# A change to a kernel

A Trainium2 kernel in raw Bass. Each change is traced through the code before it is run; then its result is given, and at the end why.

## The inputs

From the reference program:

~~~python
D_MODEL = 1024
BATCH = 1
SEQ = 512
DEPTH = 1
DEC_BATCH = 1
DEC_SEQ = 1024
PAST_LEN = 128
N_MEM = 256
GRID_W = 64
HEAD_DIM = 64
D_MIX = D_MODEL
D_SGU = D_MIX // 2
SGU_HEADS = D_SGU // HEAD_DIM
D_NA = D_MIX - D_SGU
NA_HEADS = D_NA // HEAD_DIM
D_IN = 2 * D_SGU + 3 * D_NA
CHUNK = 128
NA_KH_MAX = 8
NA_KW = 16
NA_QCOLS = 16
NA_KCOLS = 2 * NA_KW
N_COL_BLOCKS = GRID_W // NA_QCOLS
XA_HEADS = 4
XA_HEAD_DIM = 128
D_XA = XA_HEADS * XA_HEAD_DIM
N_GROUPS = 4
EXPERTS_PER_GROUP = 8
N_EXPERTS = N_GROUPS * EXPERTS_PER_GROUP
TOP_K_IN_GROUP = 2
D_EXPERT = 128
EPS = 1e-6
kernel_name = 'hymba_gmlp_natten_hmoe_encoder'
_drawn_inputs = setup_inputs
def setup_inputs(seed: int = 0) -> dict:
    key = jax.random.key(seed)
    ks = jax.random.split(key, 32)
    nrm = lambda k, shape, s: jax.random.normal(k, shape, jnp.float32) * s
    gain = lambda k, shape: 1.0 + 0.02 * jax.random.normal(k, shape, jnp.float32)
    L = DEPTH
    return {
        'x_prompt': nrm(ks[0], (BATCH, SEQ, D_MODEL), 1.0),
        'x_sample': nrm(ks[1], (DEC_BATCH, DEC_SEQ, D_MODEL), 1.0),
        'mem_prompt': nrm(ks[2], (BATCH, N_MEM, D_MODEL), 1.0),
        'mem_sample': nrm(ks[3], (DEC_BATCH, N_MEM, D_MODEL), 1.0),
        'g_mix': gain(ks[4], (L, D_MODEL)),
        'w_in': nrm(ks[5], (L, D_MODEL, D_IN), D_MODEL ** -0.5),
        'g_sgu_v': gain(ks[6], (L, D_SGU)),
        'sgu_w': nrm(ks[7], (L, SGU_HEADS, CHUNK, CHUNK), CHUNK ** -0.5),
        'sgu_b': 1.0 + nrm(ks[8], (L, SGU_HEADS, CHUNK), 0.02),
        'na_rpb': nrm(ks[9], (L, NA_HEADS, 2 * NA_KH_MAX - 1, 2 * NA_KW - 1), 0.1),
        'g_out_a': gain(ks[10], (L, D_SGU)),
        'g_out_b': gain(ks[11], (L, D_NA)),
        'w_out': nrm(ks[12], (L, D_MIX, D_MODEL), D_MIX ** -0.5),
        'g_xattn': gain(ks[13], (L, D_MODEL)),
        'g_mem': gain(ks[14], (L, D_MODEL)),
        'w_xq': nrm(ks[15], (L, D_MODEL, D_XA), D_MODEL ** -0.5),
        'w_xkv': nrm(ks[16], (L, D_MODEL, 2 * D_XA), D_MODEL ** -0.5),
        'w_xo': nrm(ks[17], (L, D_XA, D_MODEL), D_XA ** -0.5),
        'g_moe': gain(ks[18], (L, D_MODEL)),
        'w_router_group': nrm(ks[19], (L, D_MODEL, N_GROUPS), D_MODEL ** -0.5),
        'w_router_expert': nrm(ks[20], (L, D_MODEL, N_EXPERTS), D_MODEL ** -0.5),
        'w_exp_gate': nrm(ks[21], (L, N_EXPERTS, D_MODEL, D_EXPERT), D_MODEL ** -0.5),
        'w_exp_up': nrm(ks[22], (L, N_EXPERTS, D_MODEL, D_EXPERT), D_MODEL ** -0.5),
        'w_exp_down': nrm(ks[23], (L, N_EXPERTS, D_EXPERT, D_MODEL), D_EXPERT ** -0.5),
        'g_final': gain(ks[24], (D_MODEL,)),
    }
def setup_inputs(seed=0):
    import zlib
    import numpy as np
    out = dict(_drawn_inputs(seed))
    spreads = {}
    factors = {'g_sgu_v': 3.302,
     'sgu_b': 3.382,
     'g_out_a': 2.897,
     'g_out_b': 2.825,
     'g_xattn': 8.0,
     'g_mem': 5.429,
     'g_final': 8.114,
     'g_moe': 8.0}
    for name, (base, spread) in spreads.items():
        noise = np.random.default_rng([zlib.crc32(name.encode()), seed]).standard_normal(out[name].shape)
        drawn = base * np.exp(spread * noise) if base else spread * noise
        out[name] = __import__('jax').numpy.asarray(drawn.astype(out[name].dtype))
    for name, factor in factors.items():
        out[name] = (out[name] * factor).astype(out[name].dtype)
    return out
~~~

## The kernel

This version passes the check below. Parts that the changes do not touch are left out, as marked.

~~~python
import concourse.bass as bass
from concourse import mybir
from contextlib import ExitStack
F32 = mybir.dt.float32
F32R = mybir.dt.float32r
I32 = mybir.dt.int32
ALU = mybir.AluOpType
ACT = mybir.ActivationFunctionType
AX = mybir.AxisListType.X
P = 128
D = 1024
KT = D // P
SEQ_P, SEQ_S = 512, 1024
T = SEQ_P + SEQ_S
NT = T // P
CH = 512
NCH = T // CH
N_MEM = 256
HALF = 512
NH = 8
HD = 64
NPAIR = NH // 2
GW = 64
KC = 32
# ... lines 25 to 28 left out
KREL = 12
XH = 4
# ... lines 31 to 34 left out
MASKED = -1.0e30
NA_SCALE = HD ** -0.5
XA_SCALE = P ** -0.5
NA_GROUPS = [((0, 1), 4, False), ((0, 1), 0, False),
# ... lines 39 to 44 left out
def hymba_encoder(nc, a, y_prompt, y_sample):
    ctx = ExitStack()
    with ctx:
        def sem(name):
            return ctx.enter_context(nc.semaphore(name))
        def pair(name):
            return [sem(f"{name}_{j}") for j in range(2)]
        used = [0]
        def at(kb, *shape, dt=F32):
            used[0] += 1
            base = nc.sbuf_base + (-nc.sbuf_base) % 32
            return nc.alloc_sbuf_tensor_at(f"at_{kb}_{used[0]}".replace(".", "_"), [P, *shape], dt, offset=base + int(kb * 1024))[:]
        bank = [ctx.enter_context(nc.psum_tensor(f"bank{i}", [P, 512], F32)) for i in range(8)]
        def dram(name, shape, dt=F32):
            return nc.dram_tensor(name, shape, dt, kind="Internal").ap()
        y_mix = dram("y_mix", [T, 2 * HALF])
        v_att = dram("v_att", [T, HALF])
        rpb_pad = dram("rpb_pad", [NH * 15, 96])
        xn_moe = dram("xn_moe", [T, D])
        slot_tok = dram("slot_tok", [NBLK * P, 1], I32)
        y_exp = dram("y_exp", [NBLK * P, D])
        ident = at(192, P)
# ... lines 67 to 71 left out
        ms = small[:, 64:96]
        ms_eps = small[:, 96:128]
        rs = small[:, 128:160]
        na_st = small[:, 160:192]
        xa_st = small[:, 192:224]
# ... lines 77 to 84 stand in the diff
        sq_junk = at(186, HALF)
        sgu_nat = at(188, NH, P)
        sgu_wT = at(194, NH, P)
        gv_row = at(198, HALF)
        na_bias = at(96, NPAIR, 3, KREL, KC)
        na_bias_row = at(114, NPAIR, 3, KREL, KC)
        w_qk = [at(132 + 4 * j, KT, P) for j in range(2)]
        w_qk_hi = [at(kb, KT, P, dt=F32R) for kb in (140, 194)]
        w_qk_lo = [at(132 + 4 * j, KT, P, dt=F32R) for j in range(2)]
        xT_hi = at(0, KT, T, dt=F32R)
        xT_lo = at(48, KT, T, dt=F32R)
        bias_src = at(200, 3, 15, KC)
        pad_t = at(206, 96)
        qk = at(144, NH, T)
        vals = at(0, NKG * 4, HALF)
# ... lines 100 to 103 left out
        H = at(0, NT, D)
        w_out = [at(48 + 16 * n, KT, HALF) for n in range(2)]
        w_out_hi = [at(kb, KT, HALF, dt=F32R) for kb in (80, 128)]
        w_out_lo = [at(48 + 16 * n, KT, HALF, dt=F32R) for n in range(2)]
        y_cat = [at(96 + 4 * j, D) for j in range(2)]
        x_res = [at(104 + 4 * j, D) for j in range(2)]
        y_T = [at(112 + 4 * j, KT, P) for j in range(2)]
        y_hi = [at(176 + 4 * j, KT, P, dt=F32R) for j in range(2)]
        y_lo = [at(112 + 4 * j, KT, P, dt=F32R) for j in range(2)]
        yb_junk = at(198, HALF)
        mem_in = [at(120 + 4 * j, D) for j in range(2)]
        w_xkv = at(144, KT, D)
        mem_T = at(176, KT, 4 * P)
        k_mem = at(128, XH, 4 * P)
        v_mem = at(136, 4, HALF)
        hs = [at(194 + 4 * j, D) for j in range(2)]
        w_xq = at(80, KT, HALF)
        w_xo = at(144, XH, D)
        h_T = at(176, KT, CH)
# ... lines 123 to 126 left out
        r_T = [at(168 + 4 * j, KT, P) for j in range(2)]
        w_rt = at(202, KT, NG + NE)
# ... lines 129 to 148 left out
        before = at(182.5, P)
# ... lines 150 to 155 left out
        w_gu = [at(kb, 2, KT, FE) for kb in slots_kb]
        w_dn = [at(kb + 8, D) for kb in slots_kb]
        x_g = [at(144 + 4 * j, D) for j in range(2)]
        x_gT = [at(152 + 4 * j, KT, P) for j in range(2)]
# ... lines 160 to 162 left out
        y_st = [at(164 + 4 * j, D) for j in range(2)]
        y_g = [[at(144 + 8 * j + 4 * n, D) for n in range(2)] for j in range(2)]
        out_st = [at(160 + 4 * j, D) for j in range(2)]
        gf_row = at(172, D)
        blk = ctx.enter_context(nc.Block())
        w_in_here = [sem(f"w_in_here_{n}") for n in range(3)]
        consts_here = sem("consts_here")
        sgu_w_here = sem("sgu_w_here")
        x_here = pair("x_here")
        w_qk_here = pair("w_qk_here")
        pad_here, bias_here = sem("pad_here"), sem("bias_here")
        vals_here = [sem(f"vals_here_{n}") for n in range(NKG // 2)]
        v_stored, ya_stored = pair("v_stored"), pair("ya_stored")
        na_stored = pair("na_stored")
# ... lines 177 to 183 stand in the diff
                             "mix_bias", "ya_mul", "ya_sq", "ya_eps", "ya_rs", "yan_ready"))
        att_done, att_copied = sem("att_done"), sem("att_copied")
        qk_done, qk_evac_v, qk_evac_s = pair("qk_done"), pair("qk_evac_v"), pair("qk_evac_s")
        hi_made, lo_made = sem("hi_made"), sem("lo_made")
# ... lines 188 to 192 left out
        y_here, xr_here = pair("y_here"), pair("xr_here")
        yb_ready, yt_done = pair("yb_ready"), pair("yt_done")
        yT_evac, wo_done, h_added = sem("yT_evac"), sem("wo_done"), pair("h_added")
        mem_here = pair("mem_here")
        n_sq, n_eps, n_rs, n_ready, nt_done, nt_evac = (sem(n) for n in ("n_sq", "n_eps", "n_rs", "n_ready", "nt_done", "nt_evac"))
        xn_stored = pair("xn_stored")
# ... lines 199 to 206 left out
        xg_here = pair("xg_here")
        xgt_done, xgt_evac, gu_done, e_silu, e_act, et_done, et_evac, y_done, y_evac_s, y_evac_v = (
            sem(n) for n in ("xgt_done", "xgt_evac", "gu_done", "e_silu", "e_act", "et_done", "et_evac", "y_done", "y_evac_s", "y_evac_v"))
        y_sent, all_sent, unused_filled = pair("y_sent"), sem("all_sent"), sem("unused_filled")
        f_add, f_out = sem("f_add"), sem("f_out")
        yg_here, out_sent = pair("yg_here"), pair("out_sent")
# ... lines 213 to 223 left out
        for c in range(NCH):
            nxt = []
            if c + 1 < NCH:
                stages += [("T", norms.index(("h", TPC * (c + 1) + n))) for n in range(TPC)]
                nxt = [("q", c + 1, h) for h in range(XH)]
            stages += [("S", 8 * c + s) for s in range(4)]
            for s in range(8):
                if s < len(nxt):
                    stages.append(("mm", len(groups)))
                    groups.append(nxt[s])
# ... lines 234 to 272 left out
        def expert_blocks(eng, body):
            rounds = NE // RING
            for n in range(RING):
                body(n, n // 2, n, 0, False)
            with eng.Fori(1, rounds - 1) as r:
                for n in range(RING):
                    body(RING * r + n, RING // 2 * r + n // 2, n, r, False)
            for n in range(RING):
                r = rounds - 1
                body(RING * r + n, RING // 2 * r + n // 2, n, r, n == RING - 1)
        def overflow_blocks(eng, body):
            used = eng.value_load(over_n[0:1, 0:1], min_val=0, max_val=NOVER)
            with eng.Fori(0, NOVER // 4) as i:
                for n in range(4):
                    with eng.If(used > 4 * i + n):
                        body(NE + 4 * i + n, NE // 2 + 2 * i + n // 2, n, NE // RING + i)
# ... lines 289 to 302 stand in the diff
            dve.wait_ge(hi_made, place + 1)
            nc.vector.tensor_tensor(lo, x, hi.bitcast(F32), ALU.subtract).then_inc(lo_made, 1)
        def split_products(out, terms):
            for k, (w_hi, w_lo, x_hi, x_lo) in enumerate(terms):
                nc.tensor.matmul(out, w_hi, x_hi, start=(k == 0), stop=False)
                nc.tensor.matmul(out, w_lo, x_hi, start=False, stop=False)
                last = nc.tensor.matmul(out, w_hi, x_lo, start=False, stop=(k == len(terms) - 1))
            return last
        def first_then_loop(eng, n, body):
            body(0)
            with eng.Fori(1, n) as i:
                body(i)
        def tiles(eng, body, pairs=NT // 2):
            for j in range(2):
                body(0, j, False)
            with eng.Fori(1, pairs - 1) as i:
                for j in range(2):
# ... lines 320 to 325 stand in the diff
            def column(name):
                return a[name][0].rearrange("(k p) -> p k", p=P)
            sp.dma_start(sgu_nat, a["sgu_w"][0].rearrange("h p q -> p h q")).then_inc(sgu_w_here, 16)
            sp.dma_start(g_mix, column("g_mix"), allow_slow_non_contiguous=True).then_inc(consts_here, 16)
# ... lines 330 to 336 left out
            sp.dma_start(w_uvv[1], w_in[:, :, HALF:2 * HALF]).then_inc(w_in_here[1], 16)
            sp.dma_start(w_uvv[0], w_in[:, :, 0:HALF]).then_inc(w_in_here[0], 16)
            sp.dma_start(w_uvv[2], w_in[:, :, 4 * HALF:5 * HALF]).then_inc(w_in_here[2], 16)
            rpb = a["na_rpb"][0]
            sp.wait_ge(fill_made, 1)
            sp.dma_start(pad_t[0:NH * 15, 39:55], rpb.rearrange("h r c -> (h r) c")[:, 7:23]).then_inc(pad_here, 16)
            sp.wait_ge(pad_here, 16)
            sp.dma_start(rpb_pad, pad_t[0:NH * 15, :]).then_inc(pad_here, 16)
            sp.wait_ge(pad_here, 32)
            sp.wait_ge(fill_made, 2)
            pad = rpb_pad.rearrange("(h r) c -> h r c", r=15)
            spread = 0
            for qc in range(QC):
                dst = bias_src[qc:P:QC]
                for kind in range(3):
# ... lines 352 to 354 left out
                    elif kind == 2 and qc > 8:
                        d, s = dst[:, 2, :, QC:KC], rpb[:, :, 15 - qc:31 - qc]
                    else:
                        d, s = dst[:, kind], pad[:, :, start:start + KC]
# ... lines 359 to 378 stand in the diff
            for j in range(2):
                sp.wait_ge(v_stored[j], 16 * NT // 2)
                sp.wait_ge(qk_done[j], NH // 2)
# ... lines 382 to 385 left out
            for n in range(2):
                cols = a["w_out"][0][:, n * HALF:(n + 1) * HALF]
                sp.dma_start(w_out[n], cols.rearrange("(k p) n -> p k n", p=P)).then_inc(w_out_here, 16)
            def head_pair(hp):
                for g in range(NKG):
                    sp.wait_ge(o_evac, 4 * (NKG * hp + g + 1))
                    for half in range(2):
                        dst = y_mix[g * GTOK:(g + 1) * GTOK, bass.ds(HALF + (2 * hp + half) * HD, HD)]
                        sp.dma_start(dst.rearrange("(n q) d -> q n d", n=4),
                                     na_o[g % 2][half * HD:(half + 1) * HD]).then_inc(na_stored[g % 2], 16)
            first_then_loop(sp, NPAIR, head_pair)
# ... lines 397 to 399 left out
            def load_rows(i, j, x_rows):
                sp.wait_ge(yt_done[j], i)
                sp.dma_start(y_cat[j], y_mix[bass.ds((2 * i + j) * P, P)]).then_inc(y_here[j], 16)
# ... lines 403 to 415 left out
            with sp.Fori(2, NT // 2) as i:
                for j in range(2):
                    load_rows(i, j, a["x_sample"][0][bass.ds(i * GTOK - SEQ_P, GTOK)])
# ... lines 419 to 423 left out
            def load_expert(e, n, used):
                if used is not None:
                    sp.wait_ge(y_done, used)
                one = slice(e, e + 1) if isinstance(e, int) else bass.ds(e, 1)
# ... lines 428 to 435 left out
            for n in range(first_moe, len(norms)):
# ... lines 437 to 439 left out
                if t == TPC - 1:
                    sp.wait_ge(mm_done, n_groups["q", NCH - 1, XH - 1] + 1)
# ... lines 442 to 445 left out
            with sp.Fori(0, NE // RING - 1) as r:
# ... lines 447 to 449 left out
            def load_overflow(b, half, n, r):
                e = sp.value_load(over_e[0:1, bass.ds(b - NE, 1)], min_val=0, max_val=NE - 1)
# ... lines 452 to 465 left out
        def _(pool):
            xp, xsm = a["x_prompt"][0], a["x_sample"][0]
            for j in range(2):
                pool.dma_start(x_in[j], xp[j * P:(j + 1) * P]).then_inc(x_here[j], 16)
            pool.memset(neg_half, -0.5).then_inc(const_made, 1)
            pool.memset(eps, EPS).then_inc(const_made, 1)
            pool.memset(ident, 0.0).then_inc(ident_made, 1)
            pool.wait_ge(ident_made, 1)
            pool.affine_select(out=ident, in_=ident, compare_op=ALU.not_equal, fill=1.0, base=0,
                               pattern=[[-1, P]], channel_multiplier=1).then_inc(ident_made, 1)
            pool.wait_ge(const_made, 2)
            def rsqrt(col, squares, n_sq, eps_sem, n_eps, out_sem):
                pool.wait_ge(squares, n_sq)
                pool.tensor_tensor(ms_eps[:, col:col + 1], ms[:, col:col + 1], eps, ALU.add).then_inc(eps_sem, 1)
# ... lines 480 to 486 stand in the diff
            def tile_work(i, j, last, next_rows):
                t = 2 * i + j
                if j == 0:
# ... lines 490 to 500 left out
            pool.tensor_scalar(bias_src, bias_src, -1.0, 0.0, ALU.mult, ALU.add).then_inc(bias_neg, 1)
            with pool.Fori(1, NT // 2 - 1) as i:
                for j in range(2):
# ... lines 504 to 509 stand in the diff
                pool.memset(q_diag[j], 0.0).then_inc(diag_zero, 1)
            pool.wait_ge(diag_zero, 2)
            for j in range(2):
                pool.wait_ge(qk_evac_v[j], 2 * (NH // 2))
                pool.wait_ge(qk_evac_s[j], NH // 2)
# ... lines 515 to 521 left out
            first_then_loop(pool, NPAIR, head_pair)
            def rsqrt_pair(i, j):
                n = i + 1 + NT // 2
                rsqrt(j, x_sq[j], n, x_eps[j], n, x_rs[j])
            tiles(pool, lambda i, j, last: rsqrt_pair(i, j))
            for n in range(len(norms)):
                rsqrt(4 + n % 2, n_sq, n + 1, n_eps, n + 1, n_rs)
            pool.wait_ge(mm_done, n_groups["q", NCH - 1, XH - 1] + 1)
# ... lines 530 to 544 left out
            for k in range(2):
                for t in range(NT):
                    pool.indirect_dma_start(out=slot_tok, out_offset=bass.IndirectOffsetOnAxis(ap=slot[:, k, t:t + 1], axis=0),
# ... lines 548 to 553 left out
            def gather(rows, j):
                pool.indirect_dma_start(out=x_g[j], out_offset=None, in_=xn_moe,
                                        in_offset=bass.IndirectOffsetOnAxis(ap=rows, axis=0)).then_inc(xg_here[j], 16)
# ... lines 557 to 566 left out
            def gather_y(t):
                if t >= 2:
                    pool.wait_ge(f_add, 2 * (t - 1))
                for k in range(2):
                    pool.indirect_dma_start(out=y_g[t % 2][k], out_offset=None, in_=y_exp,
                                            in_offset=bass.IndirectOffsetOnAxis(ap=slot[:, k, t:t + 1], axis=0)).then_inc(yg_here[t % 2], 16)
# ... lines 573 to 575 left out
                    gather_y(t + 1)
                n = len(norms) + t
                rsqrt(4 + n % 2, n_sq, n + 1, n_eps, n + 1, n_rs)
        @blk.scalar
# ... lines 580 to 594 stand in the diff
                if not last:
                    square_x(*nxt)
                act.wait_ge(v_done, t + 1)
                act.wait_ge(vn_ready, t)
                nc.scalar.activation(v_g, bank[2][:], ACT.Gelu_apprx_tanh).then_inc(v_gelu, 1)
                act.wait_ge(v_gelu, t + 1)
                act.wait_ge(ya_sq, t)
                nc.scalar.activation(sq_junk, v_g, ACT.Square, scale=HALF ** -0.5,
                                     accum_out=ms[:, 2:3]).then_inc(v_sq, 1)
                act.wait_ge(u_done, t + 1)
# ... lines 605 to 611 stand in the diff
                act.wait_ge(att_copied, t + 1)
                act.dma_start(v_att[bass.ds(t * P, P)], v_st[j]).then_inc(v_stored[j], 16)
                act.wait_ge(ya_mul, t + 1)
                act.wait_ge(v_sq, t + 1)
                nc.scalar.activation(sq_junk, y_a, ACT.Square, scale=HALF ** -0.5,
                                     accum_out=ms[:, 3:4]).then_inc(ya_sq, 1)
                act.wait_ge(yan_ready, t + 1)
                for r in range(2):
                    dst = y_mix[bass.ds(i * GTOK, GTOK), 0:HALF].rearrange("(n r c) d -> n r c d", n=4, r=QROWS)
                    act.dma_start(dst[:, 2 * j + r], y_an[j][r * GW:(r + 1) * GW]).then_inc(ya_stored[j], 16)
            tiles(act, tile_work)
# ... lines 623 to 625 left out
            def split_w(i, j):
                act.wait_ge(w_qk_here[j], 16 * (i + 1))
                act.wait_ge(qk_done[j], i)
                make_hi(act, split_w_qk(i, j), w_qk_hi[j], w_qk[j])
            act.wait_ge(att_done, NT)
# ... lines 631 to 638 stand in the diff
                    nc.scalar.activation(qk[:, 2 * i + j, CH:2 * CH], bank[3 * j + 1][:], ACT.Copy).then_inc(qk_evac_s[j], 1)
                    if not last:
                        split_w(i + 1, j)
            channel_tiles(0)
            with act.Fori(1, NH // 2 - 1) as i:
                channel_tiles(i)
            channel_tiles(NH // 2 - 1, True)
            def head_pair(hp):
                base = NSTEP * hp
                def exps(s):
                    width = len(NA_GROUPS[s // 2][0]) * P
                    act.wait_ge(s_min, base + s + 1)
                    for n in range(2):
                        p = na_p[s % 2][:, n, 0:width]
                        nc.scalar.activation(p, p, ACT.Exp, bias=na_st[:, 2 * (s % 2) + n:2 * (s % 2) + n + 1], scale=-1.0,
                                             accum_out=na_st[:, 4 + 2 * (s % 2) + n:5 + 2 * (s % 2) + n]).then_inc(p_exp, 1)
                def evac_pT(s):
# ... lines 656 to 658 left out
                    nc.scalar.activation(na_pT[s % 2][:, 0, 0:width], bank[4][:, 0:width], ACT.Copy).then_inc(pt_evac_s, 1)
# ... lines 660 to 666 left out
            make_hi(act, split_w_out(0), w_out_hi[0], w_out[0])
            with act.Fori(1, NPAIR) as hp:
                head_pair(hp)
            def square_y(i, j):
                act.wait_ge(y_here[j], 16 * (i + 1))
                act.wait_ge(x_sq[1 - j], NT // 2 + i + j)
                nc.scalar.activation(yb_junk, y_cat[j][:, HALF:], ACT.Square, scale=HALF ** -0.5,
                                     accum_out=ms[:, j:j + 1]).then_inc(x_sq[j], 1)
            def split_y_tile(i, j):
                t = 2 * i + j
                act.wait_ge(yT_evac, 2 * (t + 1))
                make_hi(act, split_y(t), y_hi[j], y_T[j])
            square_y(0, 0)
# ... lines 680 to 691 stand in the diff
            def wait_source(eng, n):
                kind, t = norms[n]
                if kind == "mem":
                    eng.wait_ge(mem_here[n % 2], 16 * (n // 2 + 1))
                elif kind == "h":
                    eng.wait_ge(h_added[t % 2], 2 * (t // 2 + 1))
                else:
                    eng.wait_ge(mm_evac, n_groups["xo", t, 1] + 1)
            act.wait_ge(x_sq[1], NT)
            for what, n in order:
                if what == "pre":
# ... lines 703 to 708 left out
                    nc.scalar.activation(hs[n % 2], source(n), ACT.Square, scale=D ** -0.5,
                                         accum_out=ms[:, 4 + n % 2:5 + n % 2]).then_inc(n_sq, 1)
                elif what == "S":
# ... lines 712 to 714 left out
                    for h in range(2):
                        k = 2 * (n % 4) + h
                        nc.scalar.activation(p_x[n % 4][:, h], bank[6 + n % 2][:, h * N_MEM:(h + 1) * N_MEM], ACT.Exp,
                                             bias=xa_st[:, 8 + k:9 + k], scale=XA_SCALE,
                                             accum_out=xa_st[:, 16 + k:17 + k]).then_inc(px_exp, 1)
                elif what == "PT":
# ... lines 721 to 724 left out
                    nc.scalar.activation(pT_x[:, 2 * hp:2 * hp + 2, :, t * P:(t + 1) * P],
                                         bank[2 + n % 2][:].rearrange("p (h m t) -> p h m t", h=2, m=2), ACT.Copy).then_inc(ptx_evac, 1)
# ... lines 727 to 730 left out
            def expert(b, half, n, r, last=False):
# ... lines 732 to 735 left out
                nc.scalar.activation(y_st[n % 2][:, 0:HALF], bank[5][:], ACT.Copy).then_inc(y_evac_s, 1)
                act.wait_ge(y_evac_s, b + 1)
                act.wait_ge(y_evac_v, b + 1)
                act.dma_start(y_exp[bass.ds(b * P, P)], y_st[n % 2]).then_inc(y_sent[n % 2], 16)
# ... lines 740 to 746 left out
            nc.scalar.activation(xa_st[:, 0:1], xa_st[:, 0:1], ACT.Copy).then_inc(all_sent, 1)
            for t in range(NT):
# ... lines 749 to 751 left out
                n = len(norms) + t
                nc.scalar.activation(out_st[t % 2], H[:, t], ACT.Square, scale=D ** -0.5,
                                     accum_out=ms[:, 4 + n % 2:5 + n % 2]).then_inc(n_sq, 1)
        @blk.vector
# ... lines 756 to 762 stand in the diff
                nc.vector.tensor_copy(sgu_wT[:, 4 * n:4 * n + 4], bank[n][:].rearrange("p (h q) -> p h q", h=4)).then_inc(sgu_evac, 1)
# ... lines 764 to 780 stand in the diff
                if not last:
                    scale_x(*nxt)
                dve.wait_ge(v_rs, t + 1)
                dve.wait_ge(mix_done, t)
                nc.vector.scalar_tensor_tensor(v_n, v_g, rs[:, 2:3], gv_row, ALU.mult, ALU.mult).then_inc(vn_ready, 1)
                if not last:
                    evac_xT(*nxt)
                dve.wait_ge(mix_done, t + 1)
                dve.wait_ge(ya_mul, t)
                nc.vector.tensor_tensor(mixed.rearrange("p (h d) -> p h d", h=NH), bank[5][:].rearrange("p (h d) -> p h d", h=NH),
                                        sgu_b.unsqueeze(2).to_broadcast([P, NH, HD]), ALU.add).then_inc(mix_bias, 1)
# ... lines 792 to 794 left out
                nc.vector.tensor_tensor(y_a, mixed, u_g, ALU.mult).then_inc(ya_mul, 1)
                dve.wait_ge(ya_rs, t + 1)
                dve.wait_ge(ya_stored[j], 32 * i)
                nc.vector.tensor_scalar(y_an[j], y_a, rs[:, 3:4], None, ALU.mult).then_inc(yan_ready, 1)
            tiles(dve, tile_work)
            for j in range(2):
                dve.wait_ge(ya_stored[j], 16 * 2 * NT // 2)
                dve.wait_ge(v_stored[j], 16 * NT // 2)
            def split_w(i, j):
                make_lo(dve, split_w_qk(i, j), w_qk_lo[j], w_qk[j], w_qk_hi[j])
# ... lines 805 to 812 stand in the diff
                    for n in (0, 2):
                        nc.vector.tensor_copy(qk[:, 2 * i + j, n * CH:(n + 1) * CH], bank[3 * j + n][:]).then_inc(qk_evac_v[j], 1)
                    if not last:
                        split_w(i + 1, j)
            channel_tiles(0)
            with dve.Fori(1, NH // 2 - 1) as i:
                channel_tiles(i)
            channel_tiles(NH // 2 - 1, True)
            dve.wait_ge(bias_here, 16 * 3 * QC + 16 * 2 * NH * QROWS)
            def head_pair(hp):
                base = NSTEP * hp
                def scores(s):
                    keys, first, row_masked = NA_GROUPS[s // 2]
                    width = len(keys) * P
                    kind = s % 2
                    bias = (na_bias_row if row_masked else na_bias)[:, hp, kind:kind + 2, first:first + width // KC]
                    for n in range(2):
# ... lines 830 to 832 left out
                        nc.vector.scalar_tensor_tensor(
                            na_p[s % 2][:, n, 0:width].rearrange("p (r c) -> p r c", c=KC),
                            bank[2 * (s % 2) + n][:, 0:width].rearrange("p (r c) -> p r c", c=KC), -NA_SCALE,
                            bias[:, n], ALU.mult, ALU.add).then_inc(s_biased, 1)
# ... lines 837 to 846 left out
                def evac_o(s):
# ... lines 848 to 852 left out
                    for half in range(2):
# ... lines 854 to 856 left out
                        nc.vector.tensor_tensor(na_o[g % 2][rows, 2 * (s % 2):2 * (s % 2) + 2], o, r, ALU.mult).then_inc(o_evac, 1)
# ... lines 858 to 865 left out
            make_lo(dve, split_w_out(0), w_out_lo[0], w_out[0], w_out_hi[0])
            with dve.Fori(1, NPAIR) as hp:
                head_pair(hp)
            def scale_y(i, j):
                dve.wait_ge(x_rs[j], NT // 2 + i + 1)
                nc.vector.tensor_scalar(y_cat[j][:, HALF:], y_cat[j][:, HALF:], rs[:, j:j + 1], None, ALU.mult).then_inc(yb_ready[j], 1)
            def gain_evac(dst, n, gain, done):
                g = gain[:, 4 * n:4 * n + 4].unsqueeze(2).to_broadcast([P, 4, P])
                nc.vector.tensor_tensor(dst, bank[n][:].rearrange("p (k t) -> p k t", k=4), g, ALU.mult).then_inc(done, 1)
            def evac_yT(i, j):
                dve.wait_ge(yt_done[j], i + 1)
                dve.wait_ge(wo_done, 2 * i)
                for n in range(2):
# ... lines 879 to 901 stand in the diff
                    src = mem_in[n % 2] if norms[n][0] == "mem" else H[:, norms[n][1]]
                    nc.vector.tensor_scalar(hs[n % 2], src, rs[:, 4 + n % 2:5 + n % 2], None, ALU.mult).then_inc(n_ready, 1)
                elif what == "T":
# ... lines 905 to 918 left out
                elif what == "mm":
# ... lines 920 to 922 left out
                    if kind == "xo":
                        t, half = which
                        cols = slice(half * HALF, (half + 1) * HALF)
# ... lines 926 to 932 left out
                elif what == "S":
# ... lines 934 to 939 left out
                    nc.vector.tensor_scalar(xa_st[:, 8 + k:10 + k], xa_st[:, k:k + 2], -XA_SCALE, None, ALU.mult).then_inc(sx_neg, 1)
                elif what == "px":
# ... lines 942 to 946 left out
                    nc.vector.tensor_tensor(p_x[n % 4], p_x[n % 4], r, ALU.mult).then_inc(px_ready, 1)
            done = [0]
            def step(ins):
                done[0] += 1
                ins.then_inc(route, 1)
                dve.wait_ge(route, done[0])
            def over_tokens(v, n):
                return v.unsqueeze(2).to_broadcast([P, NT, n])
            def first_max(out, scores, peak, order_of, tmp, best):
                n = scores.shape[-1]
                step(nc.vector.tensor_tensor(tmp, scores, over_tokens(peak, n), ALU.is_equal))
                step(nc.vector.tensor_tensor(tmp, tmp, order_of.unsqueeze(1).to_broadcast([P, NT, n]), ALU.mult))
# ... lines 959 to 1029 left out
            def expert(b, half, n, r, ahead):
# ... lines 1031 to 1033 left out
                nc.vector.tensor_tensor(act_e[n % 2], silu_g, bank[2][:, FE:2 * FE], ALU.mult).then_inc(e_act, 1)
# ... lines 1035 to 1038 left out
                nc.vector.tensor_copy(y_st[n % 2][:, HALF:], bank[6][:]).then_inc(y_evac_v, 1)
# ... lines 1040 to 1046 left out
            def add_experts(t):
                dve.wait_ge(yg_here[t % 2], 32 * (t // 2 + 1))
                for k in range(2):
                    if k == 1:
                        dve.wait_ge(f_add, 2 * t + 1)
                    nc.vector.scalar_tensor_tensor(H[:, t], y_g[t % 2][k], gate[:, k, t:t + 1], H[:, t], ALU.mult, ALU.add).then_inc(f_add, 1)
            add_experts(0)
            for t in range(NT):
# ... lines 1055 to 1058 left out
                nc.vector.scalar_tensor_tensor(out_st[t % 2], H[:, t], rs[:, 4 + n % 2:5 + n % 2], gf_row, ALU.mult, ALU.mult).then_inc(f_out, 1)
        @blk.tensor
        def _(pe):
            def transposes(banks, src, blocks, done, waits=()):
                for s, w in waits:
                    pe.wait_ge(s, w)
                for k in range(blocks):
                    last = nc.tensor.transpose(banks[k // 4][:, (k % 4) * P:(k % 4 + 1) * P], src(k), ident)
                last.then_inc(done, 1)
            pe.wait_ge(ident_made, 2)
            pe.wait_ge(sgu_w_here, 16)
            for n in range(2):
                for h in range(4 * n, 4 * n + 4):
                    last = nc.tensor.transpose(bank[n][:, (h % 4) * P:(h % 4 + 1) * P], sgu_nat[:, h], ident)
                last.then_inc(sgu_t, 1)
            pe.wait_ge(sgu_evac, 2)
            def transpose_x(i, j):
# ... lines 1076 to 1104 stand in the diff
                    mm = nc.tensor.matmul(bank[5][:, h * HD:(h + 1) * HD], sgu_wT[:, h], v_n[:, h * HD:(h + 1) * HD],
# ... lines 1106 to 1113 stand in the diff
                for j in range(2):
                    pe.wait_ge(lo_made, split_w_qk(i, j) + 1)
                    pe.wait_ge(qk_evac_v[j], 2 * i)
# ... lines 1117 to 1122 stand in the diff
            first_then_loop(pe, NH // 2, channel_tiles)
            for j in range(2):
                pe.wait_ge(qk_evac_v[j], NH)
                pe.wait_ge(qk_evac_s[j], NH // 2)
            def head_pair(hp):
# ... lines 1128 to 1141 left out
                def transpose_p(s):
# ... lines 1143 to 1146 left out
                    for n in range(2):
                        for k in range(nk):
                            last = nc.tensor.transpose(bank[4 + n][:, k * P:(k + 1) * P], na_p[s % 2][:, n, k * P:(k + 1) * P], ident)
                    last.then_inc(pt_done, 1)
                def values(s):
# ... lines 1152 to 1157 left out
                    for n in range(2):
                        for k, kg in enumerate(keys):
                            last = nc.tensor.matmul(bank[6 + s % 2][:, n * P:(n + 1) * P], na_pT[s % 2][:, n, k * P:(k + 1) * P],
                                                    vals[:, 4 * kg + 2 * (s % 2) + n, bass.ds(hp * P, P)],
# ... lines 1162 to 1170 left out
            first_then_loop(pe, NPAIR, head_pair)
            for j in range(2):
                pe.wait_ge(na_stored[j], 16 * 2 * NPAIR * NKG // 2)
            def transpose_y(i, j):
                pe.wait_ge(yb_ready[j], i + 1)
                pe.wait_ge(yT_evac, 2 * (2 * i + j))
                for k in range(KT):
                    last = nc.tensor.transpose(bank[k // 4][:, (k % 4) * P:(k % 4 + 1) * P], y_cat[j][:, k * P:(k + 1) * P], ident)
                last.then_inc(yt_done[j], 1)
            transpose_y(0, 0)
            def out_tile(i, j, last):
                if j == 0:
                    transpose_y(i, 1)
                elif not last:
                    transpose_y(i + 1, 0)
                t = 2 * i + j
                pe.wait_ge(lo_made, split_y(t) + 1)
                pe.wait_ge(h_added[j], 2 * i)
                for n in range(2):
                    mm = split_products(bank[2 + 2 * j + n][:], [(y_hi[j][:, k], y_lo[j][:, k], w_out_hi[n][:, k], w_out_lo[n][:, k])
                                                                 for k in range(KT)])
                mm.then_inc(wo_done, 1)
# ... lines 1193 to 1262 left out
            pe.wait_ge(ptx_evac, 8 * NCH)
# ... lines 1264 to 1267 left out
            nc.tensor.transpose(bank[2][:, 0:NBLK], slot_rows_f[0:NBLK], ident[0:NBLK, 0:NBLK]).then_inc(rows_T, 1)
# ... lines 1269 to 1275 left out
            def expert(b, half, n, r, ahead):
# ... lines 1277 to 1284 left out
                nc.tensor.transpose(bank[4][:, 0:P], act_e[n % 2], ident).then_inc(et_done, 1)
# ... lines 1286 to 1315 left out
~~~

## The check

Each version is built for the chip and then run in the instruction-level simulator with its race detector on. The run must end, and the outputs must be finite and agree with the reference within bounds. A version can fail by a data race, a semaphore race, a deadlock, NaN or inf, wrong values, a read of memory that it has not written, or a refusal by the build. The simulator fills memory that was never written with NaN and refuses most reads of bytes that still belong to an earlier tile.

## Change 1, to the kernel above

~~~diff
--- before.py
+++ after.py
@@ -77,8 +77,10 @@
         w_uvv = [at(16 * n, KT, HALF) for n in range(3)]
         xT = at(48, KT, T)
         x_in = [at(144 + 4 * j, D) for j in range(2)]
-        xs = [at(152 + 4 * j, D) for j in range(2)]
-        xf = [at(160 + 4 * j, KT, P) for j in range(2)]
+        w_uvv_lo = [at(16 * n, KT, HALF, dt=F32R) for n in range(3)]
+        w_uvv_hi = [at(96 + 16 * n, KT, HALF, dt=F32R) for n in range(3)]
+        x_hi = [at(152 + 4 * j, KT, P, dt=F32R) for j in range(2)]
+        x_lo = [at(160 + 4 * j, KT, P, dt=F32R) for j in range(2)]
         v_g, v_n, u_g, mixed, y_a = (at(168 + 2 * n, HALF) for n in range(5))
         y_an = [at(178 + 2 * j, HALF) for j in range(2)]
         v_st = [at(182 + 2 * j, HALF) for j in range(2)]
@@ -177,7 +179,6 @@
         const_made, ident_made, fill_made, bias_neg = (sem(n) for n in ("const_made", "ident_made", "fill_made", "bias_neg"))
         x_sq, x_eps, x_rs, xs_ready, xt_done = (pair(n) for n in ("x_sq", "x_eps", "x_rs", "xs_ready", "xt_done"))
         xf_evac = sem("xf_evac")
-        xT_copied = pair("xT_copied")
         sgu_t, sgu_evac = sem("sgu_t"), sem("sgu_evac")
         v_done, u_done, v_gelu, u_gelu, v_sq, v_eps, v_rs, vn_ready, mix_done, mix_bias, ya_mul, ya_sq, ya_eps, ya_rs, yan_ready = (
             sem(n) for n in ("v_done", "u_done", "v_gelu", "u_gelu", "v_sq", "v_eps", "v_rs", "vn_ready", "mix_done",
@@ -289,14 +290,19 @@
         NSTEP = 2 * NKG
         def na_steps():
             return [(2 * g + n, g, (2 * n, 2 * n + 1)) for g in range(NKG) for n in range(2)]
+        W_UVV_PLACE = {1: 0, 0: 2, 2: 3}
+        def split_x(t):
+            return 1 if isinstance(t, int) and t == 0 else 3 + t
         def split_xT(n):
-            return n
+            return 3 + NT + (0 if n == 0 else n + 1)
         def split_w_qk(i, j):
-            return NCH + 2 * i + j
+            if isinstance(i, int) and i == 0 and j == 0:
+                return split_xT(0) + 1
+            return 3 + NT + NCH + 2 * i + j
         def split_w_out(n):
-            return NCH + NH + n
+            return 3 + NT + NCH + NH + n
         def split_y(t):
-            return NCH + NH + 2 + t
+            return 3 + NT + NCH + NH + 2 + t
         def make_hi(act, place, hi, x):
             nc.scalar.activation(hi, x, ACT.Copy).then_inc(hi_made, 1)
         def make_lo(dve, place, lo, x, hi):
@@ -320,6 +326,14 @@
                     body(i, j, False)
             for j in range(2):
                 body(pairs - 1, j, j == 1)
+        def out_tiles(eng, body):
+            for j in range(2):
+                body(0, j, False, False)
+            with eng.Fori(1, NT // 2 - 1) as i:
+                for j in range(2):
+                    body(i, j, False, False)
+            for j in range(2):
+                body(NT // 2 - 1, j, j == 1, True)
         @blk.sync
         def _(sp):
             w_in = a["w_in"][0].rearrange("(k p) n -> p k n", p=P)
@@ -359,20 +373,27 @@
                     sp.dma_start(d, s).then_inc(bias_here, 16)
                     spread += 16
             sp.wait_ge(bias_here, spread)
-            sp.wait_ge(bias_neg, 1)
-            sp.wait_ge(fill_made, 3)
-            for h in range(NH):
+            def channel_tiles(i):
+                for j in range(2):
+                    sp.wait_ge(qk_done[j], i)
+                    sp.dma_start(w_qk[j], w_in[:, :, bass.ds(2 * HALF + (2 * i + j) * P, P)]).then_inc(w_qk_here[j], 16)
+            def spread_bias(h):
                 for qr in range(QROWS):
                     p0 = (h % 2) * HD + qr * QC
                     src = bias_src[h * QC:(h + 1) * QC]
                     sp.dma_start(na_bias[p0:p0 + QC, h // 2], src[:, :, 3 - qr:15 - qr]).then_inc(bias_here, 16)
                     sp.dma_start(na_bias_row[p0:p0 + QC, h // 2, :, qr:qr + 8], src[:, :, 3:11]).then_inc(bias_here, 16)
-            def channel_tiles(i):
-                for j in range(2):
-                    sp.wait_ge(qk_done[j], i)
-                    sp.dma_start(w_qk[j], w_in[:, :, bass.ds(2 * HALF + (2 * i + j) * P, P)]).then_inc(w_qk_here[j], 16)
-            first_then_loop(sp, NH // 2, channel_tiles)
-            sp.wait_ge(fill_made, 4)
+            sp.wait_ge(att_done, NT)
+            channel_tiles(0)
+            sp.wait_ge(bias_neg, 2)
+            for h in range(NH // 2):
+                spread_bias(h)
+            channel_tiles(1)
+            for h in range(NH // 2, NH):
+                spread_bias(h)
+            with sp.Fori(2, NH // 2) as i:
+                channel_tiles(i)
+            sp.wait_ge(fill_made, 3)
             for b in range(NE, NBLK):
                 sp.dma_start(y_exp[b * P:(b + 1) * P].rearrange("p (a c) -> p a c", c=256),
                              zeros.unsqueeze(1).to_broadcast([P, D // 256, 256])).then_inc(unused_filled, 16)
@@ -480,7 +501,7 @@
                 pool.wait_ge(eps_sem, n_eps)
                 pool.tensor_tensor(rs[:, col:col + 1], ms_eps[:, col:col + 1], neg_half, ALU.pow).then_inc(out_sem, 1)
             def load_x(rows, i, j):
-                pool.wait_ge(xs_ready[j], i)
+                pool.wait_ge(xt_done[j], i)
                 pool.dma_start(x_in[j], rows).then_inc(x_here[j], 16)
             def norm_x(i, j):
                 rsqrt(j, x_sq[j], i + 1, x_eps[j], i + 1, x_rs[j])
@@ -504,6 +525,8 @@
                     tile_work(i, j, False, lambda j: xsm[bass.ds((2 * (i + 1) + j) * P - SEQ_P, P)])
             for j in range(2):
                 tile_work(NT // 2 - 1, j, j == 1, None)
+            pool.wait_ge(att_done, NT)
+            pool.memset(na_bias_row, -MASKED).then_inc(bias_neg, 1)
             for j in range(2):
                 pool.wait_ge(qk_done[j], NH // 2)
             for j in range(2):
@@ -580,15 +603,21 @@
         def _(act):
             def square_x(i, j):
                 act.wait_ge(x_here[j], 16 * (i + 1))
-                act.wait_ge(xt_done[j], i)
-                nc.scalar.activation(xs[j], x_in[j], ACT.Square, scale=D ** -0.5,
-                                     accum_out=ms[:, j:j + 1]).then_inc(x_sq[j], 1)
-            def copy_xT(i, j):
+                nc.scalar.activation(xT[:, :, bass.ds((2 * i + j) * P, P)], x_in[j].rearrange("p (k t) -> p k t", k=KT), ACT.Square,
+                                     scale=D ** -0.5, accum_out=ms[:, j:j + 1]).then_inc(x_sq[j], 1)
+            def split_w_in(n):
+                act.wait_ge(w_in_here[n], 16)
+                make_hi(act, W_UVV_PLACE[n], w_uvv_hi[n], w_uvv[n])
+            def split_x_tile(i, j):
                 t = 2 * i + j
                 act.wait_ge(xf_evac, 2 * (t + 1))
-                nc.scalar.activation(xT[:, :, bass.ds(t * P, P)], xf[j], ACT.Copy).then_inc(xT_copied[j], 1)
+                act.wait_ge(att_done, 2 * i)
+                make_hi(act, split_x(t), x_hi[j], xT[:, :, bass.ds(t * P, P)])
             square_x(0, 0)
-            copy_xT(0, 0)
+            split_w_in(1)
+            split_x_tile(0, 0)
+            split_w_in(0)
+            split_w_in(2)
             def tile_work(i, j, last):
                 t = 2 * i + j
                 nxt = (i, 1) if j == 0 else (i + 1, 0)
@@ -605,7 +634,7 @@
                 act.wait_ge(ya_mul, t)
                 nc.scalar.activation(u_g, bank[3][:], ACT.Gelu_apprx_tanh).then_inc(u_gelu, 1)
                 if not last:
-                    copy_xT(*nxt)
+                    split_x_tile(*nxt)
                 act.wait_ge(att_done, t + 1)
                 act.wait_ge(v_stored[j], 16 * i)
                 nc.scalar.activation(v_st[j], bank[4][:], ACT.Copy).then_inc(att_copied, 1)
@@ -631,8 +660,9 @@
             act.wait_ge(mix_done, NT)
             for n in range(NCH):
                 make_hi(act, split_xT(n), xT_hi[:, :, n * CH:(n + 1) * CH], xT[:, :, n * CH:(n + 1) * CH])
-            for j in range(2):
-                split_w(0, j)
+                if n == 0:
+                    split_w(0, 0)
+            split_w(0, 1)
             def channel_tiles(i, last=False):
                 for j in range(2):
                     act.wait_ge(qk_done[j], i + 1)
@@ -680,12 +710,13 @@
             act.wait_ge(pt_done, NPAIR * NSTEP)
             make_hi(act, split_w_out(1), w_out_hi[1], w_out[1])
             split_y_tile(0, 0)
-            def out_tile(i, j, last):
+            square_y(0, 1)
+            def out_tile(i, j, last, last_pair):
+                if not last_pair:
+                    square_y(i + 1, j)
                 if not last:
-                    nxt = (i, 1) if j == 0 else (i + 1, 0)
-                    square_y(*nxt)
-                    split_y_tile(*nxt)
-            tiles(act, out_tile)
+                    split_y_tile(*((i, 1) if j == 0 else (i + 1, 0)))
+            out_tiles(act, out_tile)
             def source(n):
                 kind, t = norms[n]
                 return mem_in[n % 2] if kind == "mem" else H[:, t]
@@ -756,7 +787,6 @@
         def _(dve):
             nc.vector.memset(pad_t, MASKED).then_inc(fill_made, 1)
             nc.vector.memset(bias_src, MASKED).then_inc(fill_made, 1)
-            nc.vector.memset(na_bias_row, -MASKED).then_inc(fill_made, 1)
             nc.vector.memset(zeros, 0.0).then_inc(fill_made, 1)
             for n in range(2):
                 dve.wait_ge(sgu_t, n + 1)
@@ -764,17 +794,23 @@
             dve.wait_ge(consts_here, 16 * 8)
             def scale_x(i, j):
                 dve.wait_ge(x_rs[j], i + 1)
-                nc.vector.tensor_scalar(xs[j], x_in[j], rs[:, j:j + 1], None, ALU.mult).then_inc(xs_ready[j], 1)
+                nc.vector.tensor_scalar(x_in[j], x_in[j], rs[:, j:j + 1], None, ALU.mult).then_inc(xs_ready[j], 1)
             def evac_xT(i, j):
                 dve.wait_ge(xt_done[j], i + 1)
-                dve.wait_ge(att_done, 2 * i)
-                dve.wait_ge(xT_copied[j], i)
+                t = 2 * i + j
                 for n in range(2):
                     g = g_mix[:, 4 * n:4 * n + 4].unsqueeze(2).to_broadcast([P, 4, P])
-                    nc.vector.tensor_tensor(xf[j][:, 4 * n:4 * n + 4], bank[n][:].rearrange("p (k t) -> p k t", k=4), g,
+                    nc.vector.tensor_tensor(xT[:, 4 * n:4 * n + 4, bass.ds(t * P, P)], bank[n][:].rearrange("p (k t) -> p k t", k=4), g,
                                             ALU.mult).then_inc(xf_evac, 1)
+                dve.wait_ge(att_done, 2 * i)
+                make_lo(dve, split_x(t), x_lo[j], xT[:, :, bass.ds(t * P, P)], x_hi[j])
+            def split_w_in(n):
+                make_lo(dve, W_UVV_PLACE[n], w_uvv_lo[n], w_uvv[n], w_uvv_hi[n])
             scale_x(0, 0)
+            split_w_in(1)
             evac_xT(0, 0)
+            split_w_in(0)
+            split_w_in(2)
             def tile_work(i, j, last):
                 t = 2 * i + j
                 nxt = (i, 1) if j == 0 else (i + 1, 0)
@@ -805,8 +841,9 @@
             for n in range(NCH):
                 c = slice(n * CH, (n + 1) * CH)
                 make_lo(dve, split_xT(n), xT_lo[:, :, c], xT[:, :, c], xT_hi[:, :, c])
-            for j in range(2):
-                split_w(0, j)
+                if n == 0:
+                    split_w(0, 0)
+            split_w(0, 1)
             def channel_tiles(i, last=False):
                 for j in range(2):
                     dve.wait_ge(qk_done[j], i + 1)
@@ -879,23 +916,25 @@
                     gain_evac(y_T[j][:, 4 * n:4 * n + 4], n, g_out, yT_evac)
             def split_y_tile(i, j):
                 make_lo(dve, split_y(2 * i + j), y_lo[j], y_T[j], y_hi[j])
-            scale_y(0, 0)
+            for j in range(2):
+                scale_y(0, j)
             evac_yT(0, 0)
             make_lo(dve, split_w_out(1), w_out_lo[1], w_out[1], w_out_hi[1])
             split_y_tile(0, 0)
-            def add_rows(i, j, last):
+            def add_rows(i, j, last, last_pair):
                 if not last:
                     nxt = (i, 1) if j == 0 else (i + 1, 0)
-                    scale_y(*nxt)
                     evac_yT(*nxt)
                     split_y_tile(*nxt)
+                if not last_pair:
+                    scale_y(i + 1, j)
                 t = 2 * i + j
                 dve.wait_ge(wo_done, t + 1)
                 dve.wait_ge(xr_here[j], 32 * (i + 1))
                 for n in range(2):
                     cols = slice(n * HALF, (n + 1) * HALF)
                     nc.vector.tensor_tensor(H[:, t, cols], bank[2 + 2 * j + n][:], x_res[j][:, cols], ALU.add).then_inc(h_added[j], 1)
-            tiles(dve, add_rows)
+            out_tiles(dve, add_rows)
             for what, n in order:
                 if what == "pre":
                     dve.wait_ge(n_rs, n + 1)
@@ -1076,29 +1115,30 @@
                 pe.wait_ge(xs_ready[j], i + 1)
                 pe.wait_ge(xf_evac, 2 * (2 * i + j))
                 for k in range(KT):
-                    last = nc.tensor.transpose(bank[k // 4][:, (k % 4) * P:(k % 4 + 1) * P], xs[j][:, k * P:(k + 1) * P], ident)
+                    last = nc.tensor.transpose(bank[k // 4][:, (k % 4) * P:(k % 4 + 1) * P], x_in[j][:, k * P:(k + 1) * P], ident)
                 last.then_inc(xt_done[j], 1)
-            def project(i, j, out, w, done):
-                for k in range(KT):
-                    last = nc.tensor.matmul(out[:], xf[j][:, k], w[:, k], start=(k == 0), stop=(k == KT - 1))
-                last.then_inc(done, 1)
+            def project(i, j, out, n, done):
+                split_products(out[:], [(x_hi[j][:, k], x_lo[j][:, k], w_uvv_hi[n][:, k], w_uvv_lo[n][:, k])
+                                        for k in range(KT)]).then_inc(done, 1)
             transpose_x(0, 0)
             def tile_work(i, j, last):
                 t = 2 * i + j
-                pe.wait_ge(xf_evac, 2 * (t + 1))
-                pe.wait_ge(w_in_here[1], 16)
+                first = isinstance(t, int) and t == 0
+                pe.wait_ge(lo_made, split_x(t) + 1)
                 pe.wait_ge(v_gelu, t)
-                project(i, j, bank[2], w_uvv[1], v_done)
-                pe.wait_ge(w_in_here[0], 16)
+                project(i, j, bank[2], 1, v_done)
+                if first:
+                    pe.wait_ge(lo_made, W_UVV_PLACE[0] + 1)
                 pe.wait_ge(u_gelu, t)
-                project(i, j, bank[3], w_uvv[0], u_done)
+                project(i, j, bank[3], 0, u_done)
                 if j == 0:
                     transpose_x(i, 1)
                 elif not last:
                     transpose_x(i + 1, 0)
-                pe.wait_ge(w_in_here[2], 16)
+                if first:
+                    pe.wait_ge(lo_made, W_UVV_PLACE[2] + 1)
                 pe.wait_ge(att_copied, t)
-                project(i, j, bank[4], w_uvv[2], att_done)
+                project(i, j, bank[4], 2, att_done)
                 pe.wait_ge(vn_ready, t + 1)
                 pe.wait_ge(mix_bias, t)
                 for h in range(NH):
@@ -1106,8 +1146,6 @@
                                           start=True, stop=True)
                 mm.then_inc(mix_done, 1)
             tiles(pe, tile_work)
-            for j in range(2):
-                pe.wait_ge(xT_copied[j], NT // 2)
             pe.wait_ge(mix_bias, NT)
             pe.wait_ge(att_copied, NT)
             def channel_tiles(i):
@@ -1117,6 +1155,8 @@
                     pe.wait_ge(qk_evac_s[j], i)
                     for n in range(NCH):
                         c = slice(n * CH, (n + 1) * CH)
+                        if isinstance(i, int) and i == 0 and j == 0:
+                            pe.wait_ge(lo_made, split_xT(n) + 1)
                         last = split_products(bank[3 * j + n][:], [(w_qk_hi[j][:, k], w_qk_lo[j][:, k], xT_hi[:, k, c], xT_lo[:, k, c])
                                                                    for k in range(KT)])
                     last.then_inc(qk_done[j], 1)
~~~

### Trace

1. The diff, in order.
 - Buffers: `xs` and `xf` go. `w_uvv_lo` lies over `w_uvv` (0–48 KiB), `w_uvv_hi` is at 96–144, `x_hi` at 152–160, `x_lo` at 160–168.
 - `xT_copied` goes, and the `hi_made`/`lo_made` places are renumbered.
 - `out_tiles` is added, with a `last_pair` flag.
 - SP: the `w_qk` loads and bias spread are reordered behind `att_done`. `bias_neg` is awaited at 2, `fill_made` at 3.
 - Pool: `load_x` waits on `xt_done`, and the `na_bias_row` memset moves here.
 - ACT: squares go into `xT`, weights and x tiles are split, and the first `w_qk` split moves. `square_y` runs a pair ahead.
 - DVE: scaling in place in `x_in`, evacuation straight into `xT`, lo parts, and `scale_y` moved ahead.
 - PE: three-term products for u, v and att, with waits per xT chunk.

2. Space in 96–144. Do new tiles meet live ones? `na_bias` is 4·3·12·32·4 = 18432 bytes, 96–114. `na_bias_row` is 114–132, `w_qk` 132–140 and `w_qk_hi[0]` 140–144. All four now lie over `w_uvv_hi`. SP has `sp.wait_ge(att_done, NT)` before the loads and the spread, and Pool has the same wait before its memset. ACT's write of `w_qk_hi[0]` also follows `att_done` at NT. The last att projection retires the last read of `w_uvv_hi`, since PE matmuls complete in order. This overlap is ordered.

3. Split places, with NT = 12 and NCH = 3. W1 takes 0, x tile 0 takes 1, W0 takes 2, W2 takes 3, and x tile t takes 3+t (4 to 14). Then xT 0 takes 15, w_qk(0,0) 16, xT 1 17, xT 2 18 and w_qk(0,1) 19. Next w_qk(1,0) is 20 and w_qk(3,1) is 25. w_out takes 26 and 27, and y tile t takes 28+t. ACT and DVE issue in this same order. `t` is a plain 0 only in the peeled first trip, so the numbers agree.

4. Is each lo part made before PE reads it? Tile 0 waits `lo_made` ≥ 2, covering W1 and x tile 0, then ≥ 3 for W0 and ≥ 4 for W2. Tile 1 waits ≥ 5, which covers them all. The first channel tile waits ≥ 17 and then 16, 18 and 19 per chunk. The next waits ≥ 20. Every read is covered.

5. `x_in` and `xT`. The reload waits `xt_done[j]`, so the transpose's reads are over. The square's junk in tile t's xT columns precedes the real evacuation through `x_sq`, `x_rs`, `xs_ready`, `xt_done`. DVE's read of its own xT write follows `hi_made`, which ACT raises after `xf_evac` ≥ 2(t+1). That supplies the semaphore which the Trainium skill's VectorE page asks for on a same-engine read after write. Reuse of `x_hi` and `x_lo` waits `att_done` ≥ 2i, enough for tile 2(i−1)+j.

6. Does the first phase stall? For t' = 2, DVE in tile 1 stands in `make_lo` after `vn_ready`. ACT's split needs `u_gelu` of tile 1 and `att_done` ≥ 2. PE gives the latter after `transpose_x(1, 0)`, whose `xs_ready` came from the earlier `scale_x`, and after `att_copied` ≥ 1 from tile 0. Nothing there waits on DVE's later work. The Pool lines around `load_x` are left out, but the transpose needs only work from the preceding tile, so no printed line closes a cycle.

7. Bias path. `bias_neg` reaches 2 only after both the negation and the memset. `zeros` is now the third `fill_made` increment. DVE waits for the full `bias_here` total. SP serves `channel_tiles(0)`, (1), and then 2 and 3 in the loop, with the same `qk_done` thresholds. Nothing is dropped.

8. The y phase's opening, by engine. ACT runs:
 - `square_y(0, 0)`
 - `act.wait_ge(pt_done, NPAIR * NSTEP)` and the `split_w_out(1)` hi
 - `split_y_tile(0, 0)`, which begins `act.wait_ge(yT_evac, 2 * (t + 1))`, that is ≥ 2
 - only then `square_y(0, 1)`.

 DVE runs `for j in range(2): scale_y(0, j)`, and only then `evac_yT(0, 0)`.

9. Can DVE get through `scale_y(0, 1)`? It waits `dve.wait_ge(x_rs[j], NT // 2 + i + 1)`, that is `x_rs[1]` ≥ 7. The first phase left it at 6, one per i from 0 to 5. The seventh comes from Pool's `rsqrt_pair(0, 1)`, which waits `x_sq[1]` ≥ 7. The first phase also left `x_sq[1]` at 6, and its seventh increment is ACT's `square_y(0, 1)`.

10. Can ACT reach that instruction? It must pass `yT_evac` ≥ 2. That semaphore is raised only by `gain_evac(..., yT_evac)` inside DVE's `evac_yT`, and the first call is `evac_yT(0, 0)`, placed after `scale_y(0, 1)`. The cycle is: ACT waits for DVE's evacuation, DVE for Pool's `x_rs[1]`, Pool for ACT's square. PE's `transpose_y(0, 0)` can finish, since `yb_ready[0]` is raised, but it raises only `yt_done[0]`. The old order called only `scale_y(0, 0)` before `evac_yT(0, 0)`, and `square_y(0, 1)` came inside the first `out_tile`, with DVE's `scale_y(0, 1)` likewise later.

11. Could a left-out line break the cycle? The ACT lines from `square_y(0, 0)` to `out_tile` are printed without a gap, and so are the DVE lines from `scale_y` on. Each engine blocks in its own program order, so nothing later can help.

12. The steady state. ACT out_tile(0,0) squares (1,0), then splits (0,1). DVE evacuates (0,1), splits it, then scales (1,0). That order would flow, but it is never entered.

13. Forecast. The earlier phases look ordered and correctly counted. The opening of the output projection closes a three-engine cycle on every schedule, so the run should stop there before any output exists.

Verdict before the run: it deadlocks (chance of passing: 3 in 100).

### Result

The version deadlocked.

~~~text
DeadlockException: Deadlock detected!
simulate(): machine quiescent with 9 timeline(s) still parked — deadlock:
  Core 0: DVE waits for PL, PL waits for ACT, ACT waits for DVE.
  The program has branches, so an instruction said to be still to come may never run.
  Core 0: DVE is stuck at I-4110 (TensorScalarPtr, kernel.py:908): x_rs_1 (Sem129) is 6 and must be >= 7. PL I-1302 (TensorTensor, kernel.py:502) would add 1, but comes 1 instruction after I-1300, where PL is stuck; 2 more instructions would add to it.
  Core 0: PL is stuck at I-1300 (TensorTensor, kernel.py:500): x_sq_1 (Sem125) is 6 and must be >= 7. ACT I-2479 (Activation, kernel.py:703) would add 1, but comes 2 instructions after I-2476, where ACT is stuck; 2 more instructions would add to it.
  Core 0: ACT is stuck at I-2476 (Activation, kernel.py:307): yT_evac (Sem187) is 0 and must be >= 2. DVE I-4113 (TensorTensor, kernel.py:911) would add 1, but comes 2 instructions after I-4110, where DVE is stuck; 11 more instructions would add to it.
  Core 0: PE is stuck at I-7132 (EventSemaphore, just before kernel.py:1218): yb_ready_1 (Sem184) is 0 and must be >= 1. DVE I-4110 (TensorScalarPtr, kernel.py:908) would add 1, but DVE is stuck at it; 2 more instructions would add to it.
  Core 0: SP is stuck at I-619 (DMACopy, kernel.py:427): h_added_0 (Sem189) is 0 and must be >= 2. DVE I-4
~~~

## Trying a fix

Steps 8 to 10 found this cycle: DVE holds at x_rs_1 (6, needs 7), Pool at x_sq_1 (6, needs 7), ACT at yT_evac (0, needs 2). The repair issues `square_y(0, 1)` before `split_y_tile(0, 0)`, keeping the early scaling. The SP message is cut.

~~~diff
--- before.py
+++ after.py
@@ -710,6 +710,6 @@
             act.wait_ge(pt_done, NPAIR * NSTEP)
             make_hi(act, split_w_out(1), w_out_hi[1], w_out[1])
+            square_y(0, 1)
             split_y_tile(0, 0)
-            square_y(0, 1)
             def out_tile(i, j, last, last_pair):
                 if not last_pair:
~~~

`square_y(0, 1)` needs only `y_here[1]` and ACT's own `x_sq[0]` at 7, so Pool can raise `x_rs[1]` to 7 and DVE can reach `evac_yT(0, 0)`. Squares leave `hi_made` alone, so no place moves. Later, `y_cat` for pair i+1 is loaded after `yt_done[j]` of pair i, before anything that DVE would block. The main risk is a fault in the later phases, which the deadlock kept from running, or in the left-out SP loads. Chance of passing: 88 in 100.

The patched version passed the check.

The run confirms that the moved square breaks the cycle and that the later phases pass in the simulator; the patched version was not run on a chip. The patch cures the fault. It keeps the early scaling, but puts the first y tile's hi split behind `y_here[1]`. The forecast's "before anything that DVE would block" is too strong: the message has an SP load waiting for `h_added_0`, which DVE raises, and the next `y_cat` load likely follows it. `add_rows(0, 0)` raises it before `scale_y(1, 1)`. Moving `scale_y(0, 1)` behind `evac_yT(0, 0)` would be another place to mend.

## Why change 1 failed

The rule comes from the code and the message: each engine stops at its unmet wait and never reaches a later increment in its own program order. Before the change, DVE's first evacuation needed, of ACT's `square_y` calls, only `square_y(0, 0)`, which ACT issues before its wait for that evacuation, so the wait was safe.

A chip would hang too (not run): the Trainium skill's page on debugging hangs names unsatisfiable semaphore waits as a cause.

The trace in hindsight. The forecast was right, and steps 8 to 10 decided it. Step 6 rested partly on left-out Pool lines around `load_x`; the first run reached the y phase, so that phase does not stall in the simulator. Step 12's steady order, "would flow", is kept by the patched version, whose pass settles it there. The place numbers of step 3 and the bias counts of step 7 are likewise carried unchanged into the patched version.

To carry over. When a change moves work ahead in a software pipeline across several engines, write out each engine's opening sequence before the first loop trip. Check that every moved wait has its increment, through each intermediate engine, ahead of any wait that depends on the waiting engine's later work.
